# Double-buffering the transposed activations in the expert loop, and reordering the tensor engine's work inside a pair of experts

A Trainium2 kernel in raw Bass, reviewed for correctness before it was run.

## The reference

~~~python
import jax, jax.numpy as jnp
from jax import lax
import numpy as np
D_MODEL = 1024
BATCH = 1
SEQ = 256
DEPTH = 1
MEM_LEN = 256
MOBA_HEAD_DIM = 64
MOBA_HEADS = (D_MODEL // 2) // MOBA_HEAD_DIM
MOBA_WIDTH = MOBA_HEADS * MOBA_HEAD_DIM
MOBA_BLOCK = 256
MOBA_TOPK = 3
MOBA_Q_CHUNK = 16
GDN_HEAD_DIM = 128
GDN_HEADS = (D_MODEL // 2) // GDN_HEAD_DIM
GDN_WIDTH = GDN_HEADS * GDN_HEAD_DIM
GDN_CONV = 4
GDN_CHUNK = 64
MIX_WIDTH = MOBA_WIDTH + GDN_WIDTH
IN_SPLITS = [MOBA_WIDTH, MOBA_WIDTH, MOBA_WIDTH, 3 * GDN_WIDTH, GDN_WIDTH, GDN_HEADS, GDN_HEADS]
IN_PROJ_WIDTH = sum(IN_SPLITS)
XATTN_HEADS = 4
XATTN_HEAD_DIM = 128
XATTN_WIDTH = XATTN_HEADS * XATTN_HEAD_DIM
N_EXPERTS = 32
TOP_K = 4
D_FF_EXPERT = D_MODEL
SWIGLU_LIMIT = 7.0
SWIGLU_ALPHA = 1.702
MOE_BLOCK = 128
RMS_EPS = 1e-6
kernel_name = 'hybrid_moba_gdn_moe_block'
def rms_norm(x, g):
    xf = x.astype(jnp.float32)
    y = xf * lax.rsqrt(jnp.mean(xf * xf, axis=-1, keepdims=True) + RMS_EPS)
    return (y * g.astype(jnp.float32)).astype(x.dtype)
def l2norm(x):
    xf = x.astype(jnp.float32)
    return (xf * lax.rsqrt(jnp.sum(xf * xf, axis=-1, keepdims=True) + RMS_EPS)).astype(x.dtype)
def split_last(t, sizes):
    return jnp.split(t, np.cumsum(sizes)[:-1].tolist(), axis=-1)
def moba_attention(q, k, v):
    B, S, H, d = q.shape
    s_pad = -(-S // MOBA_BLOCK) * MOBA_BLOCK
    pad = ((0, 0), (0, s_pad - S), (0, 0), (0, 0))
    q, k, v = (jnp.pad(t, pad).transpose(0, 2, 1, 3) for t in (q, k, v))
    nb = s_pad // MOBA_BLOCK
    k_sel_n = min(MOBA_TOPK, nb)
    k_blk = k.reshape(B, H, nb, MOBA_BLOCK, d)
    v_blk = v.reshape(B, H, nb, MOBA_BLOCK, d)
    k_mean = jnp.mean(k_blk.astype(jnp.float32), axis=3)
    gate = jnp.einsum('bhsd,bhnd->bhsn', q.astype(jnp.float32), k_mean)
    q_blk = jnp.arange(s_pad) // MOBA_BLOCK
    past = jnp.arange(nb)[None, :] < q_blk[:, None]
    gate = jnp.where(past[None, None], gate, -jnp.inf)
    _, sel_idx = lax.top_k(gate, k_sel_n)
    sel_valid = jnp.arange(k_sel_n)[None, :] < q_blk[:, None]
    scale = d ** -0.5
    b_ix = jnp.arange(B)[:, None, None, None]
    h_ix = jnp.arange(H)[None, :, None, None]
    def chunk_attend(c):
        start = c * MOBA_Q_CHUNK
        q_c = lax.dynamic_slice_in_dim(q, start, MOBA_Q_CHUNK, axis=2)
        sel_c = lax.dynamic_slice_in_dim(sel_idx, start, MOBA_Q_CHUNK, axis=2)
        valid_c = lax.dynamic_slice_in_dim(sel_valid, start, MOBA_Q_CHUNK, axis=0)
        blk = start // MOBA_BLOCK
        k_own = lax.dynamic_index_in_dim(k_blk, blk, axis=2, keepdims=False)
        v_own = lax.dynamic_index_in_dim(v_blk, blk, axis=2, keepdims=False)
        k_g = k_blk[b_ix, h_ix, sel_c]
        v_g = v_blk[b_ix, h_ix, sel_c]
        s_sel = jnp.einsum('bhqd,bhqkjd->bhqkj', q_c, k_g).astype(jnp.float32) * scale
        s_sel = jnp.where(valid_c[None, None, :, :, None], s_sel, -jnp.inf)
        s_sel = s_sel.reshape(B, H, MOBA_Q_CHUNK, k_sel_n * MOBA_BLOCK)
        q_pos = start + jnp.arange(MOBA_Q_CHUNK)
        k_pos = blk * MOBA_BLOCK + jnp.arange(MOBA_BLOCK)
        s_own = jnp.einsum('bhqd,bhjd->bhqj', q_c, k_own).astype(jnp.float32) * scale
        s_own = jnp.where((k_pos[None, :] <= q_pos[:, None])[None, None], s_own, -jnp.inf)
        p = jax.nn.softmax(jnp.concatenate([s_sel, s_own], axis=-1), axis=-1).astype(v.dtype)
        p_sel = p[..., :k_sel_n * MOBA_BLOCK].reshape(B, H, MOBA_Q_CHUNK, k_sel_n, MOBA_BLOCK)
        p_own = p[..., k_sel_n * MOBA_BLOCK:]
        return (jnp.einsum('bhqkj,bhqkjd->bhqd', p_sel, v_g)
                + jnp.einsum('bhqj,bhjd->bhqd', p_own, v_own))
    out = lax.map(chunk_attend, jnp.arange(s_pad // MOBA_Q_CHUNK))
    out = out.transpose(1, 0, 3, 2, 4).reshape(B, s_pad, H, d)
    return out[:, :S]
def causal_short_conv(x, w):
    S = x.shape[1]
    xp = jnp.pad(x, ((0, 0), (GDN_CONV - 1, 0), (0, 0)))
    return sum(w[j] * xp[:, j:j + S] for j in range(GDN_CONV))
def gated_delta_rule(q, k, v, g, beta):
    B, S, H, dk = q.shape
    dv = v.shape[-1]
    out_dtype = v.dtype
    C = GDN_CHUNK
    N = S // C
    f32 = jnp.float32
    def to_chunks(t):
        t = jnp.moveaxis(t.astype(f32), 2, 1)
        return t.reshape(B, H, N, C, *t.shape[3:])
    q, k, v, g, beta = (to_chunks(t) for t in (q, k, v, g, beta))
    q = q * dk ** -0.5
    g = jnp.cumsum(g, axis=-1)
    idx = jnp.arange(C)
    causal = idx[:, None] >= idx[None, :]
    strict = idx[:, None] > idx[None, :]
    decay = jnp.exp(jnp.where(causal, g[..., :, None] - g[..., None, :], -jnp.inf))
    k_beta = k * beta[..., None]
    a_strict = jnp.where(strict, jnp.einsum('bhnid,bhnjd->bhnij', k_beta, k) * decay, 0.0)
    rhs = jnp.concatenate([v * beta[..., None], k_beta * jnp.exp(g)[..., None]], axis=-1)
    uw = lax.linalg.triangular_solve(a_strict + jnp.eye(C, dtype=f32), rhs,
                                     left_side=True, lower=True, unit_diagonal=True)
    u, w = uw[..., :dv], uw[..., dv:]
    qk = jnp.einsum('bhnid,bhnjd->bhnij', q, k) * decay
    g_last = g[..., -1]
    q_dec = q * jnp.exp(g)[..., None]
    k_dec = k * jnp.exp(g_last[..., None] - g)[..., None]
    xs = tuple(jnp.moveaxis(t, 2, 0) for t in (u, w, qk, q_dec, k_dec, g_last))
    def step(state, inp):
        u_n, w_n, qk_n, qd_n, kd_n, gl_n = inp
        v_new = u_n - jnp.einsum('bhck,bhkv->bhcv', w_n, state)
        o_n = (jnp.einsum('bhck,bhkv->bhcv', qd_n, state)
               + jnp.einsum('bhij,bhjv->bhiv', qk_n, v_new))
        state = state * jnp.exp(gl_n)[..., None, None] + jnp.einsum('bhck,bhcv->bhkv', kd_n, v_new)
        return state, o_n
    _, o = lax.scan(step, jnp.zeros((B, H, dk, dv), f32), xs)
    o = o.transpose(1, 0, 3, 2, 4).reshape(B, S, H, dv)
    return o.astype(out_dtype)
def gated_deltanet(qkv, z, b, a, conv_w, A_log, dt_bias, norm_g):
    B, S, _ = qkv.shape
    qkv = jax.nn.silu(causal_short_conv(qkv, conv_w))
    q, k, v = (t.reshape(B, S, GDN_HEADS, GDN_HEAD_DIM) for t in jnp.split(qkv, 3, axis=-1))
    q, k = l2norm(q), l2norm(k)
    beta = jax.nn.sigmoid(b.astype(jnp.float32))
    g = -jnp.exp(A_log.astype(jnp.float32)) * jax.nn.softplus(a.astype(jnp.float32) + dt_bias.astype(jnp.float32))
    o = gated_delta_rule(q, k, v, g, beta)
    o = rms_norm(o, norm_g) * jax.nn.silu(z).reshape(B, S, GDN_HEADS, GDN_HEAD_DIM)
    return o.reshape(B, S, GDN_WIDTH)
def parallel_mixer(h, w_in, conv_w, A_log, dt_bias, gdn_norm_g, moba_norm_g, w_out):
    B, S, _ = h.shape
    proj = h @ w_in
    mq, mk, mv, gqkv, gz, gb, ga = split_last(proj, IN_SPLITS)
    heads = lambda t: t.reshape(B, S, MOBA_HEADS, MOBA_HEAD_DIM)
    o_moba = moba_attention(heads(mq), heads(mk), heads(mv)).reshape(B, S, MOBA_WIDTH)
    o_moba = rms_norm(o_moba, moba_norm_g)
    o_gdn = gated_deltanet(gqkv, gz, gb, ga, conv_w, A_log, dt_bias, gdn_norm_g)
    return jnp.concatenate([o_moba, o_gdn], axis=-1) @ w_out
def memory_cross_attention(h, m, w_q, w_kv, w_o):
    B, S, _ = h.shape
    M = m.shape[1]
    q = (h @ w_q).reshape(B, S, XATTN_HEADS, XATTN_HEAD_DIM)
    k, v = (t.reshape(B, M, XATTN_HEADS, XATTN_HEAD_DIM) for t in jnp.split(m @ w_kv, 2, axis=-1))
    s = jnp.einsum('bshd,bmhd->bhsm', q, k).astype(jnp.float32) * XATTN_HEAD_DIM ** -0.5
    p = jax.nn.softmax(s, axis=-1).astype(v.dtype)
    o = jnp.einsum('bhsm,bmhd->bshd', p, v).reshape(B, S, XATTN_WIDTH)
    return o @ w_o
def moe_ffn(h, router_w, router_b, w_gate_up, b_gate_up, w_down, b_down):
    B, S, D = h.shape
    T = B * S
    hf = h.reshape(T, D)
    logits = (hf @ router_w + router_b).astype(jnp.float32)
    top_logits, top_idx = lax.top_k(logits, TOP_K)
    gates = jax.nn.softmax(top_logits, axis=-1).astype(h.dtype)
    n_rows = T * TOP_K
    flat_e = top_idx.reshape(-1)
    flat_tok = jnp.arange(n_rows, dtype=jnp.int32) // TOP_K
    flat_gate = gates.reshape(-1)
    order = jnp.argsort(flat_e)
    e_sorted = flat_e[order]
    counts = jnp.bincount(flat_e, length=N_EXPERTS)
    padded = (counts + MOE_BLOCK - 1) // MOE_BLOCK * MOE_BLOCK
    group_start = jnp.cumsum(counts) - counts
    padded_end = jnp.cumsum(padded)
    padded_start = padded_end - padded
    dest = padded_start[e_sorted] + (jnp.arange(n_rows) - group_start[e_sorted])
    n_blocks = -(-n_rows // MOE_BLOCK) + N_EXPERTS
    R = n_blocks * MOE_BLOCK
    row_tok = jnp.zeros((R,), jnp.int32).at[dest].set(flat_tok[order])
    row_gate = jnp.zeros((R,), h.dtype).at[dest].set(flat_gate[order])
    block_expert = jnp.minimum(
        jnp.searchsorted(padded_end, jnp.arange(n_blocks) * MOE_BLOCK, side='right'), N_EXPERTS - 1)
    x_rows = hf[row_tok].reshape(n_blocks, MOE_BLOCK, D)
    def expert_block(args):
        xb, e = args
        gu = xb @ w_gate_up[e] + b_gate_up[e]
        gate, up = gu[..., :D_FF_EXPERT], gu[..., D_FF_EXPERT:]
        gate = jnp.minimum(gate, SWIGLU_LIMIT)
        up = jnp.clip(up, -SWIGLU_LIMIT, SWIGLU_LIMIT)
        act = (up + 1.0) * gate * jax.nn.sigmoid(SWIGLU_ALPHA * gate)
        return act @ w_down[e] + b_down[e]
    y_rows = lax.map(expert_block, (x_rows, block_expert))
    y = jnp.zeros_like(hf).at[row_tok].add(y_rows.reshape(R, D) * row_gate[:, None])
    return y.reshape(B, S, D)
def setup_inputs(seed: int = 0) -> dict:
    key = jax.random.key(seed)
    ks = jax.random.split(key, 32)
    f32 = jnp.float32
    nrm = lambda k, shape, s: jax.random.normal(k, shape, f32) * s
    gain = lambda k, n: 1.0 + 0.01 * jax.random.normal(k, (DEPTH, n), f32)
    L = DEPTH
    dt = jnp.exp(jax.random.uniform(ks[6], (L, GDN_HEADS), f32, np.log(1e-3), np.log(1e-1)))
    return {
        'x': nrm(ks[0], (BATCH, SEQ, D_MODEL), 1.0),
        'mem': nrm(ks[1], (BATCH, MEM_LEN, D_MODEL), 1.0),
        'norm_mix_g': gain(ks[2], D_MODEL),
        'w_in': nrm(ks[3], (L, D_MODEL, IN_PROJ_WIDTH), D_MODEL ** -0.5),
        'gdn_conv_w': nrm(ks[4], (L, GDN_CONV, 3 * GDN_WIDTH), GDN_CONV ** -0.5),
        'gdn_A_log': jnp.log(jax.random.uniform(ks[5], (L, GDN_HEADS), f32, 1.0, 16.0)),
        'gdn_dt_bias': dt + jnp.log(-jnp.expm1(-dt)),
        'gdn_norm_g': gain(ks[7], GDN_HEAD_DIM),
        'moba_norm_g': gain(ks[8], MOBA_WIDTH),
        'w_out': nrm(ks[9], (L, MIX_WIDTH, D_MODEL), MIX_WIDTH ** -0.5),
        'norm_xattn_g': gain(ks[10], D_MODEL),
        'norm_mem_g': gain(ks[11], D_MODEL),
        'xattn_w_q': nrm(ks[12], (L, D_MODEL, XATTN_WIDTH), D_MODEL ** -0.5),
        'xattn_w_kv': nrm(ks[13], (L, D_MODEL, 2 * XATTN_WIDTH), D_MODEL ** -0.5),
        'xattn_w_o': nrm(ks[14], (L, XATTN_WIDTH, D_MODEL), XATTN_WIDTH ** -0.5),
        'norm_ffn_g': gain(ks[15], D_MODEL),
        'router_w': nrm(ks[16], (L, D_MODEL, N_EXPERTS), D_MODEL ** -0.5),
        'router_b': nrm(ks[17], (L, N_EXPERTS), 0.01),
        'w_gate_up': nrm(ks[18], (L, N_EXPERTS, D_MODEL, 2 * D_FF_EXPERT), D_MODEL ** -0.5),
        'b_gate_up': nrm(ks[19], (L, N_EXPERTS, 2 * D_FF_EXPERT), 0.01),
        'w_down': nrm(ks[20], (L, N_EXPERTS, D_FF_EXPERT, D_MODEL), D_FF_EXPERT ** -0.5),
        'b_down': nrm(ks[21], (L, N_EXPERTS, D_MODEL), 0.01),
        'final_norm_g': 1.0 + 0.01 * jax.random.normal(ks[22], (D_MODEL,), f32),
    }
def reference(x, mem, norm_mix_g, w_in, gdn_conv_w, gdn_A_log, gdn_dt_bias, gdn_norm_g,
              moba_norm_g, w_out, norm_xattn_g, norm_mem_g, xattn_w_q, xattn_w_kv, xattn_w_o,
              norm_ffn_g, router_w, router_b, w_gate_up, b_gate_up, w_down, b_down, final_norm_g):
    for l in range(DEPTH):
        x = x + parallel_mixer(rms_norm(x, norm_mix_g[l]), w_in[l], gdn_conv_w[l], gdn_A_log[l],
                               gdn_dt_bias[l], gdn_norm_g[l], moba_norm_g[l], w_out[l])
        x = x + memory_cross_attention(rms_norm(x, norm_xattn_g[l]), rms_norm(mem, norm_mem_g[l]),
                                       xattn_w_q[l], xattn_w_kv[l], xattn_w_o[l])
        x = x + moe_ffn(rms_norm(x, norm_ffn_g[l]), router_w[l], router_b[l], w_gate_up[l],
                        b_gate_up[l], w_down[l], b_down[l])
    return rms_norm(x, final_norm_g)
_drawn_inputs = setup_inputs
def setup_inputs(seed=0):
    import zlib
    import numpy as np
    out = dict(_drawn_inputs(seed))
    spreads = {}
    factors = {'gdn_norm_g': 5.091,
     'moba_norm_g': 2.737,
     'norm_xattn_g': 8.0,
     'norm_mem_g': 8.0,
     'b_gate_up': 64.0,
     'b_down': 64.0,
     'final_norm_g': 180.434,
     'norm_ffn_g': 8.0,
     'router_b': 27.005}
    for name, (base, spread) in spreads.items():
        noise = np.random.default_rng([zlib.crc32(name.encode()), seed]).standard_normal(out[name].shape)
        drawn = base * np.exp(spread * noise) if base else spread * noise
        out[name] = __import__('jax').numpy.asarray(drawn.astype(out[name].dtype))
    for name, factor in factors.items():
        out[name] = (out[name] * factor).astype(out[name].dtype)
    return out
~~~

## The kernel before

This version passed the check below.

Parts that the change does not touch are left out, as marked.

~~~python
from contextlib import ExitStack
import numpy as np
import concourse.bass as bass
from concourse import mybir
F32 = mybir.dt.float32
BF16 = mybir.dt.bfloat16
I32 = mybir.dt.int32
U32 = mybir.dt.uint32
ALU = mybir.AluOpType
ACT = mybir.ActivationFunctionType
AX = mybir.AxisListType
P = 128
HALF = 64
D_MODEL = 1024
SEQ = 256
TILES = SEQ // P
KB = D_MODEL // P
GH = 4
MH = 8
MHD = 64
LEVELS = 6
E = 32
TOPK = 4
SLOTS = 64
PASSES = SEQ // SLOTS
PAIRS = E // 2
RING = 6
SLOT = 4096
PAIR_CHUNKS = 12
PLACES = [1, 2, 3, 4, 5, 6, 7, 8, 0]
TURN_PAIRS = 3
TURN_USES = TURN_PAIRS * PAIR_CHUNKS // len(PLACES)
TURNS = (PAIRS - 1 - TURN_PAIRS) // TURN_PAIRS
EPS = 1e-6
NEG = -1.0e30
LIMIT = 7.0
GATHER_BANK, GATED_BANK, GATE_BANK, UP_BANK, ACT_T_BANK, Y_BANK = (0, 5), 6, (1, 3), (2, 4), (0, 5), 6
COMBINE_BANK = {1: 1, 0: 3}
ALPHA = 1.702
W_ORDER = ["gdn_k", "gdn_q", "gdn_v", "mem_k", "moba_v", "moba_q", "moba_k", "gdn_z", "mem_v",
           "out_a", "out_b", "x_q", "x_o"]
PRE = len(W_ORDER)
ROWS = {"mix": 0, "mem": 8, "xattn": 16, "ffn": 24, "moba": 32, "gdn": 36, "conv": 37}
N_ROWS = 37 + 4 * 12
EARLY = [("const_cols", 3), ("x_T0", 0), ("x_T1", 1), ("gdn_k", 2), ("gdn_ba", 3), ("gdn_q", 0), ("mem_T0", 1),
         ("tok_k", 3), ("mem_T1", 2), ("gdn_v", 3), ("tok_q", 1), ("cum_g", 2), ("row_g", 0), ("mem_k", 2),
         ("k_T", 1), ("q_T", 0), ("kk", 1), ("qk", 0), ("tok_v", 3)]
MIDDLE = ["moba_v.0", "swap1", "moba_v.1", "solve_T1", "moba_v.2", "swap2", "moba_v.3", "solve_T2",
# ... lines 49 to 54 left out
LATE = ["mix_out0", "mix_out1", "x_hT0", "x_q0", "x_hT1", "x_q1", "x_score0", "x_score1", "x_probs_T0", "x_pv0",
        "x_out0", "x_probs_T1", "x_pv1", "x_out1", "f_T0", "logits0", "f_T1", "logits1", "slots", "count"]
def lay_out_jobs():
    jobs, chain = list(EARLY), 1
    for name in MIDDLE:
        base, _, quarter = name.partition(".")
        if quarter:
            if quarter == "0":
                jobs.append((base, 3))
        elif base.startswith(("score", "probs_T", "pv")):
            jobs.append((base, 2))
        else:
            jobs.append((base, chain % 2))
            chain += 1
    jobs += [(name, (n + 2) % 4) for n, name in enumerate(LATE)]
# ... lines 70 to 74 left out
JOBS = lay_out_jobs()
def bass_hybrid_block(nc, x, mem, norm_mix_g, w_in, gdn_conv_w, gdn_A_log, gdn_dt_bias, gdn_norm_g,
                      moba_norm_g, w_out, norm_xattn_g, norm_mem_g, xattn_w_q, xattn_w_kv, xattn_w_o,
                      norm_ffn_g, router_w, router_b, w_gate_up, b_gate_up, w_down, b_down, final_norm_g, out):
    with ExitStack() as ctx:
        sems = {}
        def S(name):
            if name not in sems:
                sems[name] = ctx.enter_context(nc.semaphore(name))
            return sems[name]
        ring = ctx.enter_context(nc.sbuf_tensor("ring", [P, RING * SLOT], F32))
        work = ctx.enter_context(nc.sbuf_tensor("work", [P, 27136], F32))
        small = ctx.enter_context(nc.sbuf_tensor("small", [P, 1440], F32))
        def area(at, *dims):
# ... lines 89 to 94 left out
            return v
        X, HT, M1, M2, M3, TOK, ZZ = 0, 2048, 4096, 8192, 10240, 13312, 16384
        QKT, MQ, MK, MV, OM, KM, VM, PP, PT = 17408, 18432, 20480, 21504, 22528, 23552, 24576, 25600, 26368
        x_sb = area(X, TILES, D_MODEL)
        hT = area(HT, KB, SEQ)
        oT = area(HT, KB, SEQ)
        mem_sb = area(M1, TILES, D_MODEL)
        memT = area(M1 + 2048, KB, SEQ)
        a_mat = area(M1, 8, P)
        ba_parts = area(KM, SEQ)
        w_ba = area(PT, KB, 32)
        level_l = area(M1 + 1024, 8, P)
        inv = area(M3, 8, P)
        inv_T = area(TOK, 8, P)
        decay_T = area(MK, 8, P)
        decay = area(OM, 8, P)
        u_sb = area(M1, 8, P)
        w_T = area(M1 + 1024, 8, P)
        square = area(M2, 16, P)
        g_rep = area(M2, 8, P)
        kbg = area(M2, 8, P)
        k_dec = area(M2 + 1024, 8, P)
        xn = area(M3, TILES, D_MODEL)
        conv = area(M3, 12, SEQ)
        k_T = area(M3, 8, P)
        q_T = area(M3 + 1024, 8, P)
        swap = area(M3 + 2048, 8, P)
        state = area(M3 + 2048, 4, P)
        o_tmp = area(M3 + 2560, 4, P)
        tok = area(TOK, 24, P)
        tok_k, tok_q, tok_v = tok[:, 0:8, :], tok[:, 8:16, :], tok[:, 16:24, :]
        o_gdn = tok_q
        rows = area(ZZ, P)
        z_sb = area(ZZ, 8, P)
        qk_T = area(QKT, 8, P)
        mq_T = area(MQ, 4, SEQ)
        mk_T = area(MK, 4, SEQ)
        mv_sb = area(MV, TILES, 512)
        o_moba = area(OM, TILES, 512)
        km_T = area(KM, 4, SEQ)
        vm_sb = area(VM, TILES, 512)
        m_p = area(PP, 2, 384)
        m_pT = area(PT, 2, 384)
        xq_T = area(MK, 4, SEQ)
        x_p = [area(M2, 4, SEQ), area(M2 + 1024, 4, SEQ)]
        x_pT = area(M1, 8, SEQ)
        bias_raw = area(TOK, 3072)
        bias_hi = work[:, MV:MV + 1536].bitcast(BF16)
        bias_mid = work[:, PP:PP + 1536].bitcast(BF16)
        split = [work[:, MQ + 1024 * s:MQ + 1024 * s + 1024].bitcast(BF16).rearrange("p (a b) -> p a b", b=D_MODEL)
                 for s in range(3)]
        remainder = area(M2, TILES, D_MODEL)
        xg_T = [area(M3 + 512 * s, KB, SLOTS) for s in range(2)]
        act_T = area(M3 + 1024, 4, P)
        gate_sb = area(M3 + 1536, 512)
        up_sb = area(M3 + 2048, 512)
        sig_sb = area(M3 + 2560, 512)
        y_sb = area(HT, 2, 512)
        g_T = area(HT + 1024, 2, SEQ)
        pick_gated = area(HT + 1536, TILES, 3 * SLOTS)
        pick = [work[:, HT + 1920 + 64 * s:HT + 1984 + 64 * s].bitcast(BF16).rearrange("p (a b) -> p a b", b=SLOTS)
                for s in range(2)]
        extra = {6: area(TOK, SLOT), 7: area(M1, SLOT), 8: area(MV + 1536, SLOT)}
        final_gain = area(M2, D_MODEL)
        square_junk = area(M2 + D_MODEL, 2, 512)
        half_of = lambda t, h: x_sb[:, t, 512 * h:512 * h + 512]
        at = [0]
        def tiny(n, dt=F32):
            w = n if dt == F32 or dt == I32 or dt == U32 else (n + 1) // 2
            v = small[:, at[0]:at[0] + w]
            at[0] += w
            return v if dt == F32 else v.bitcast(dt)
        ident = tiny(P)
        cols = tiny(N_ROWS)
        tri = tiny(P)
        causal = tiny(384, BF16).rearrange("p (a b) -> p a b", b=P)
        level_mask = tiny(LEVELS * P, BF16).rearrange("p (a b) -> p a b", b=P)
        fold = tiny(32)
        iota_s = tiny(SLOTS)
        ffn_gain = tiny(KB)
        before = tiny(P, BF16)
        ones = tiny(P, BF16)
        ss, rstd = tiny(TILES), tiny(TILES)
        mem_ss, mem_rstd = tiny(TILES), tiny(TILES)
        sum16, r16 = tiny(16), tiny(16)
        half_ss, half_bias = sum16[:, 0:4], sum16[:, 4:6]
        a_log, dt_bias = tiny(GH), tiny(GH)
# ... lines 182 to 212 left out
        def idx_tiles():
            b = M2
            return (work[:, b:b + 128].bitcast(I32), work[:, b + 128:b + 129].bitcast(I32),
                    work[:, b + 256:b + 384].bitcast(I32), work[:, b + 384:b + 390].bitcast(I32),
                    work[:, b + 400:b + 406].bitcast(I32), area(b + 512, P), area(b + 640, 6), area(b + 650, 6))
        ps = ctx.enter_context(nc.psum_tensor("ps", [P, 4096], F32))
        def bank(b):
            return ps[:, 512 * b:512 * b + 512]
        def pair(name):
# ... lines 222 to 272 left out
        def _(sp):
# ... lines 274 to 289 left out
            for n, name in enumerate(W_ORDER):
# ... lines 291 to 296 left out
                if n == 0:
# ... lines 298 to 302 left out
                    for t in range(TILES):
                        sp.dma_start(mem_sb[:, t, :], mem[0, t * P:(t + 1) * P, :]) \
                            .then_inc(S(f"mem_loaded{t}"), 16)
            def load_pair(i, chunk, turned, pieces=False):
                gu = [w_gate_up[0, bass.ds(2 * i + k, 1)].rearrange("e (c p j) n -> p (e c) (j n)", p=P, j=2)
                      for k in range(2)]
                dn = [w_down[0, bass.ds(2 * i + k, 1)].rearrange("e (c p j) n -> p (e c) (j n)", p=P, j=4)
                      for k in range(2)]
                for c in range(PAIR_CHUNKS):
# ... lines 312 to 322 left out
                    if pieces and c == PAIR_CHUNKS - 1:
                        for b in range(4):
                            landed = S(f"slot_loaded{s}" if b == 3 else f"piece_loaded{b}")
                            sp.dma_start(dst[:, D_MODEL * b:D_MODEL * (b + 1)],
                                         src[:, D_MODEL * b:D_MODEL * (b + 1)]).then_inc(landed, 16)
                        continue
                    sp.dma_start(dst, src).then_inc(S(f"slot_loaded{s}"), 16)
# ... lines 330 to 350 left out
        def _(pool):
# ... lines 352 to 355 left out
            nc.gpsimd.iota(p_row, pattern=[[1, P]], base=0, channel_multiplier=0)
            nc.gpsimd.iota(p_col, pattern=[[0, 1]], base=0, channel_multiplier=1).then_inc(S("indices_ready"), 1)
            nc.gpsimd.memset(w_ba, 0.0).then_inc(S("w_ba_zeroed"), 1)
            own(pool, nc.gpsimd.memset(tri, 1.0), "pool_step")
            own(pool, nc.gpsimd.affine_select(out=tri, in_=tri, compare_op=ALU.is_ge, fill=0.0, base=0,
                                              pattern=[[1, P]], channel_multiplier=-1), "pool_step")
            nc.gpsimd.memset(tri[0:HALF, HALF:P], 0.0).then_inc(S("tri_ready"), 1)
            own(pool, nc.gpsimd.memset(causal, 0.0), "pool_step")
            for b in (0, 2):
# ... lines 365 to 367 left out
            nc.gpsimd.iota(iota_s, pattern=[[1, SLOTS]], base=0, channel_multiplier=0,
                           allow_small_or_imprecise_dtypes=True).then_inc(S("iota_ready"), 1)
            own(pool, nc.gpsimd.memset(before, 1.0), "pool_step")
            nc.gpsimd.affine_select(out=before, in_=before, compare_op=ALU.is_gt, fill=0.0, base=0,
# ... lines 372 to 374 left out
            nc.gpsimd.iota(iota_e, pattern=[[1, E]], base=0, channel_multiplier=0,
                           allow_small_or_imprecise_dtypes=True).then_inc(S("iota_e_ready"), 1)
            pool.wait_ge(S("iota_e_ready"), 1)
            for s in range(3):
                nc.gpsimd.iota(part_no[32 * s:32 * s + 32], pattern=[[0, 1]], base=0, channel_multiplier=1,
                               allow_small_or_imprecise_dtypes=True).then_inc(S("part_no_ready"), 1)
                pool.wait_ge(S("part_no_ready"), s + 1)
        @block.scalar
        def _(act):
# ... lines 384 to 389 left out
            def evacuate(name, dst, src):
                filled(act, name)
                drain_done(nc.scalar.copy(dst, src), name)
            by_tile = lambda v, t: v[:, t:t + 1]
            def load_table(func):
# ... lines 395 to 411 left out
            act.wait_ge(S("ba_parts"), 1)
            nc.scalar.copy(ba_parts, pair("gdn_ba")[:, 0:SEQ]).then_inc(S("ba_parts_moved"), 1)
            silu_conv(0, "gdn_k")
            filled(act, "gdn_ba")
# ... lines 416 to 448 left out
            for name in MIDDLE:
                base = name.partition(".")[0]
                if name.startswith("score"):
                    moba_probs(int(name[-1]))
                elif name.startswith("probs_T"):
                    filled(act, name)
                    drain_done(nc.scalar.copy(m_pT, halves(name)[:, :, 0:384]), name)
                elif name.startswith("swap"):
                    evacuate(name, swap, blocks(name))
                elif name == "moba_v.3":
                    evacuate(base, mv_sb, halves(base))
                elif name == "moba_q.3":
                    evacuate(base, mq_T, pair(base).rearrange("p (b n) -> p b n", n=SEQ))
                elif name == "moba_k.3":
                    evacuate(base, mk_T, pair(base).rearrange("p (b n) -> p b n", n=SEQ))
                elif name == "gdn_z.3":
                    filled(act, base)
                    drain_done(nc.scalar.activation(z_sb, blocks(base), ACT.Silu), base)
                elif name == "u":
                    evacuate("u", u_sb, blocks("u"))
# ... lines 469 to 489 left out
            act.wait_ge(S("bias_loaded"), 96)
            nc.scalar.copy(bias_hi[0:96, :], bias_raw[0:96, :]).then_inc(S("bias_high"), 1)
            for t in range(TILES):
                drained(act, f"mix_out{t}")
                squares(x_sb, xn[:, t, :], ss, t, "x1_squared")
                root(by_tile(rstd, t), "x1_mean", t + 1, "x1_root")
                if t == 0:
                    act.wait_ge(S("bias_rest"), 1)
                    nc.scalar.copy(bias_mid[0:96, :], bias_raw[0:96, :]).then_inc(S("bias_mid"), 1)
                    act.wait_ge(S("bias_mid"), 1)
                    nc.scalar.copy(bias_hi[32:64, :], bias_mid[32:64, :]).then_inc(S("bias_placed"), 1)
                    act.wait_ge(S("bias_rest"), 2)
                    nc.scalar.copy(bias_hi[64:96, :], bias_raw[64:96, :]).then_inc(S("biases_ready"), 1)
            load_table(ACT.Exp)
            for t in range(TILES):
                evacuate(f"x_q{t}", xq_T[:, :, t * P:(t + 1) * P], blocks(f"x_q{t}")[:, 0:4, :])
            for t in range(TILES):
                act.wait_ge(S("x_bias_ready"), t + 1)
                filled(act, f"x_score{t}")
                sc = pair(f"x_score{t}").rearrange("p (b n) -> p b n", n=SEQ)
                for h in range(GH):
                    last = nc.scalar.activation(x_p[t][:, h, :], sc[:, h, :], ACT.Exp,
                                                bias=x_bias[:, 4 * t + h:4 * t + h + 1], scale=P ** -0.5,
                                                accum_out=x_sum[:, 4 * t + h:4 * t + h + 1])
                drain_done(last, f"x_score{t}")
            load_table(ACT.Sqrt)
            for t in range(TILES):
                evacuate(f"x_pv{t}", oT[:, 0:4, t * P:(t + 1) * P], blocks(f"x_pv{t}")[:, 0:4, :])
            def split_high(t):
                act.wait_ge(S("x2_normed"), t + 1)
                nc.scalar.copy(split[0][:, t, :], xn[:, t, :]).then_inc(S("split_high"), 1)
            def split_mid(t):
                act.wait_ge(S("split_rest"), t + 1)
                nc.scalar.copy(split[1][:, t, :], remainder[:, t, :]).then_inc(S("split_mid"), 1)
            def top_exp(t):
                act.wait_ge(S("top_bias_ready"), t + 1)
                nc.scalar.activation(top_e[:, t, 0:TOPK], top8[:, t, 0:TOPK], ACT.Exp, bias=top_bias[:, t:t + 1],
                                     accum_out=top_s[:, t:t + 1]).then_inc(S("top_exp"), 1)
            for t in range(TILES):
                drained(act, f"x_out{t}")
                squares(x_sb, xn[:, t, :], ss, t, "x2_squared")
                root(by_tile(rstd, t), "x2_mean", t + 1, "x2_root")
                if t == 0:
                    split_high(0)
            split_mid(0)
            split_high(1)
            top_exp(0)
            split_mid(1)
            top_exp(1)
            def expert(n, b):
                act.wait_ge(S("gate_clipped"), n)
                nc.scalar.activation(sig_sb, gate_sb, ACT.Sigmoid, scale=ALPHA).then_inc(S("gate_sigmoid"), 1)
                act.wait_ge(S("act_T_filled"), n + 1)
                nc.scalar.copy(act_T, bank(b).rearrange("p (b n) -> p b n", n=P)).then_inc(S("act_T_ready"), 1)
            def move_y(rows, after, name):
                act.wait_ge(S("down_filled"), after)
                nc.scalar.copy(y_sb[rows, 0, :], bank(Y_BANK)[rows]).then_inc(S(name), 1)
            def expert_pairs(base):
                with act.Fori(0, PAIRS - 1) as i:
                    expert(act.snap(base + 2 * i + 1), ACT_T_BANK[0])
                    m = act.snap(base + 2 * i + 2)
                    expert(m, ACT_T_BANK[1])
                    move_y(slice(0, P), m, "y0_ready")
                n, m = act.snap(base + E - 1), act.snap(base + E)
                expert(n, ACT_T_BANK[0])
                expert(m, ACT_T_BANK[1])
                move_y(slice(0, HALF), n, "y_early")
                move_y(slice(HALF, P), m, "y0_ready")
            act.wait_ge(S("split_low"), TILES)
            act.dma_start(final_gain, final_norm_g.partition_broadcast(P)).then_inc(S("final_gain_loaded"), 16)
            act.sem_inc(S("y0_ready"), 1)
            act.wait_ge(S("count_ready"), 1)
            most = act.value_load(count_i[0:1, 0:1], min_val=0, max_val=SEQ)
            expert_pairs(0)
            with act.If(most > SLOTS):
                with act.Fori(1, PASSES) as r:
                    with act.If(most > r * SLOTS):
                        expert_pairs(r * E)
            load_table(ACT.Sqrt)
            def half_squares(t, h, n):
                act.wait_ge(S("x3_half"), n)
                if n > 2:
                    act.wait_ge(S("x3_squared"), n - 2)
                nc.scalar.activation(square_junk[:, h, :], half_of(t, h), ACT.Square,
                                     accum_out=half_ss[:, 2 * t + h:2 * t + h + 1]).then_inc(S("x3_squared"), 1)
            def tile_root(t, n, squared):
                act.wait_ge(S("x3_bias"), n)
                act.wait_ge(S("x3_squared"), squared)
                nc.scalar.activation(by_tile(rstd, t), half_ss[:, 2 * t + 1:2 * t + 2], ACT.Sqrt,
                                     scale=1.0 / D_MODEL, bias=half_bias[:, t:t + 1]).then_inc(S("x3_root"), 1)
            half_squares(1, 0, 1)
            half_squares(1, 1, 2)
            half_squares(0, 0, 3)
            tile_root(1, 1, 2)
            half_squares(0, 1, 4)
            tile_root(0, 2, 4)
        @block.vector
        def _(v):
            def step(ins):
# ... lines 589 to 595 left out
            def tile_mean(t, tag):
                mean(ss[:, t:t + 1], rstd[:, t:t + 1], D_MODEL, f"{tag}_squared", t + 1, f"{tag}_mean")
            def tile_normed(t, tag):
                invert(rstd[:, t:t + 1], f"{tag}_root", t + 1)
# ... lines 600 to 617 left out
            gained_T("x_T1", hT, 1, "mix")
            mean(mem_ss, mem_rstd, D_MODEL, "mem_squared", TILES, "mem_mean")
            invert(mem_rstd, "mem_root")
            normalise(mem_sb, mem_sb, mem_rstd, "memn_ready")
# ... lines 622 to 684 left out
            rg = blocks("row_g")
            nc.vector.tensor_tensor(k_decay[0:HALF].unsqueeze(2), rg[0:HALF, :, HALF - 1:HALF],
                                    g_cum[0:HALF].unsqueeze(2), ALU.subtract)
            nc.vector.tensor_tensor(k_decay[HALF:P].unsqueeze(2), rg[HALF:P, :, P - 1:P],
                                    g_cum[HALF:P].unsqueeze(2), ALU.subtract)
            nc.vector.tensor_copy(e_last.rearrange("p (a b) -> p a b", b=2), rg[:, :, HALF - 1:P:HALF])
            drain_done(nc.vector.tensor_tensor(decay, rg, spread(g_cum, P), ALU.subtract), "row_g")
            drained(v, "row_g")
# ... lines 693 to 988 left out
            def add_combined(before):
                for k, t in enumerate((1, 0)):
# ... lines 991 to 994 left out
                    v.wait_ge(S("combined"), 2 * before + k + 2)
            def pair_of_experts(r, i, before, n, m, last, open_ended=False):
                v.wait_ge(S("gated_T_filled"), before + 1)
                nc.vector.tensor_copy(g_T, bank(GATED_BANK).rearrange("p (a b) -> p a b", b=SEQ)) \
# ... lines 999 to 1004 left out
                if last:
                    v.wait_ge(S("down_filled"), n)
                    nc.vector.tensor_copy(y_sb[HALF:P, 1, :], bank(Y_BANK + 1)[HALF:P]).then_inc(S("y_early"), 1)
                rows_left = slice(0, HALF) if last else slice(0, P)
                v.wait_ge(S("down_filled"), m)
                nc.vector.tensor_copy(y_sb[rows_left, 1, :], bank(Y_BANK + 1)[rows_left]).then_inc(S("y_ready"), 1)
                if not open_ended:
                    add_combined(before)
# ... lines 1013 to 1017 left out
            def move_slots(r):
                v.wait_ge(S("expert_stepped"), PAIRS * r + PAIRS)
                nc.vector.tensor_scalar(slot_m, slot_m, float(SLOTS), None, ALU.subtract) \
                    .then_inc(S("slots_moved"), 1)
            def expert_pass(r, before_gates, first_one=False):
                first = E * r
                nc.vector.memset(expert_no[0:96], 0.0).then_inc(S("expert_reset"), 1)
# ... lines 1025 to 1075 left out
        def _(pe):
# ... lines 1077 to 1288 left out
            def x_query(t, between):
# ... lines 1290 to 1293 left out
                for b in range(4):
                    for k in range(KB):
                        last = nc.tensor.matmul(blocks(name)[:, b, :], wv[:, k, b * P:(b + 1) * P],
                                                hT[:, k, t * P:(t + 1) * P], start=(k == 0), stop=(k == KB - 1))
                    if b == 2:
# ... lines 1299 to 1315 left out
            def x_pv(t):
# ... lines 1317 to 1319 left out
                for h in range(GH):
                    for mt in range(TILES):
                        last = nc.tensor.matmul(blocks(name)[:, h, :], vm_sb[:, mt, h * P:(h + 1) * P],
                                                x_pT[:, 2 * h + mt, t * P:(t + 1) * P],
                                                start=(mt == 0), stop=(mt == TILES - 1))
                fill_done(last, name)
            def x_out(t, between):
                name = f"x_out{t}"
                wv = weights("x_o").rearrange("p (k n) -> p k n", n=D_MODEL)
                take(pe, name)
                drained(pe, f"x_pv{t}")
                for n in range(2 * GH):
                    half, h = n // GH, n % GH
                    if n in between:
                        between[n](1)
                    last = nc.tensor.matmul(halves(name)[:, half, :], oT[:, h, t * P:(t + 1) * P],
                                            wv[:, h, 512 * half:512 * half + 512],
                                            start=(h == 0), stop=(h == GH - 1))
# ... lines 1338 to 1340 left out
            def router_logits(t):
# ... lines 1342 to 1344 left out
                for k in range(KB):
                    last = nc.tensor.matmul(pair(name)[:, 0:E], hT[:, k, t * P:(t + 1) * P], router_sb[:, k, :],
                                            start=(k == 0), stop=(k == KB - 1))
                fill_done(last, name)
# ... lines 1349 to 1375 left out
            mm(pair("slots")[:, 0:E], before, chosen_b[:, 0, :])
            nc.tensor.matmul(pair("slots")[:, E:2 * E], ones, chosen_b[:, 0, :], start=True, stop=False)
            fill_done(nc.tensor.matmul(pair("slots")[:, E:2 * E], before, chosen_b[:, 1, :],
                                       start=False, stop=True), "slots")
            take(pe, "count")
            for t in range(TILES):
                last = nc.tensor.matmul(pair("count")[:, 0:E], ones, chosen_b[:, t, :],
                                        start=(t == 0), stop=(t == TILES - 1))
            fill_done(last, "count")
# ... lines 1385 to 1387 left out
            def gather(k, n):
                dst = bank(GATHER_BANK[k])
                for b in range(KB):
                    for s in range(3):
                        for t in range(TILES):
                            last = nc.tensor.matmul(dst[:, SLOTS * b:SLOTS * b + SLOTS],
                                                    split[s][:, t, 2 * P * (b // 2) + b % 2:2 * P * (b // 2 + 1):2],
                                                    pick[k][:, t, :],
                                                    start=(s == 0 and t == 0), stop=(s == 2 and t == TILES - 1))
                last.then_inc(S("gather_filled"), 1)
            low, high = slice(0, HALF), slice(HALF, P)
            def chunk_landed(s, use, turned16):
                pe.wait_ge(S(f"slot_loaded{s}"), turned16 + 16 * (use + 1))
                return place(s)
            def gate_up(k, chunk, turned16):
                for q, (b, p) in enumerate(((GATE_BANK[k], low), (GATE_BANK[k], high),
                                            (UP_BANK[k], low), (UP_BANK[k], high))):
                    nc.tensor.matmul(bank(b)[p], choose[0:96, k, :], bias_hi[0:96, 512 * q:512 * q + 512],
                                     start=True, stop=False)
                for c in range(4):
                    s, use = chunk(4 * k + c)
                    w = chunk_landed(s, use, turned16).rearrange("p (k n) -> p k n", n=2 * D_MODEL)
                    for kk in range(2):
                        kb = 2 * c + kk
                        for q, (b, p) in enumerate(((GATE_BANK[k], low), (GATE_BANK[k], high),
                                                    (UP_BANK[k], low), (UP_BANK[k], high))):
                            last = nc.tensor.matmul(bank(b)[p], xg_T[k][:, kb, :], w[:, kk, 512 * q:512 * q + 512],
                                                    start=False, stop=(kb == KB - 1))
                    if c < 3:
                        last.then_inc(S(f"slot_free{s}"), 1)
                last.then_inc(S("gate_up_filled"), 1)
                return s
            def gate_up_done(n, s):
                pe.wait_ge(S("gate_up_filled"), n)
                pe.sem_inc(S(f"slot_free{s}"), 1)
            def act_turned(k, n):
                pe.wait_ge(S("act_ready"), n)
                for b in range(4):
                    last = turn("", bank(ACT_T_BANK[k])[:, P * b:P * b + P], up_sb[:, b:512:4])
                last.then_inc(S("act_T_filled"), 1)
            def down_bias(k):
                places = ((0, low), (1, high)) if k == 0 else ((0, high), (1, low))
                for q, (y, p) in enumerate(places):
                    nc.tensor.matmul(bank(Y_BANK + y)[p], choose[0:96, k, :],
                                     bias_hi[0:96, 2048 + 512 * q:2560 + 512 * q], start=True, stop=False)
            def down(k, c, chunk, turned16, pieces=False):
                places = ((0, low), (1, high)) if k == 0 else ((0, high), (1, low))
                s, use = chunk(8 + 2 * k + c)
                if not pieces:
                    chunk_landed(s, use, turned16)
                w = place(s).rearrange("p (k n) -> p k n", n=D_MODEL)
                for b in range(4):
                    if pieces and b < 3:
                        pe.wait_ge(S(f"piece_loaded{b}"), 16)
                    elif pieces:
                        chunk_landed(s, use, turned16)
                    for q, (y, p) in enumerate(places):
                        last = nc.tensor.matmul(bank(Y_BANK + y)[p], act_T[:, b, HALF * c:HALF * c + HALF],
                                                w[:, b, 512 * q:512 * q + 512],
                                                start=False, stop=(c == 1 and b == 3))
                if c == 1:
                    last.then_inc(S("down_filled"), 1)
                else:
                    last.then_inc(S(f"slot_free{s}"), 1)
                return s
            def down_done(n, s):
                pe.wait_ge(S("down_filled"), n)
                pe.sem_inc(S(f"slot_free{s}"), 1)
            def combine(t, q, rows, start, stop):
                return nc.tensor.matmul(bank(COMBINE_BANK[t] + q), g_T[rows, q, P * t:P * t + P], y_sb[rows, q, :],
                                        start=start, stop=stop)
            def pair_of_experts(r, i, before, n, m, chunk, turned16, final=False, pieces=False):
                pe.wait_ge(S("gathered"), E * r + 2 * i + 1)
                pe.wait_ge(S("expert_chosen"), E * r + 2 * i + 2)
                pe.wait_ge(S("combined"), 2 * before + 1)
                s = gate_up(0, chunk, turned16)
                pe.wait_ge(S("gated_picked"), PAIRS * r + i + 1)
                pe.wait_ge(S("y0_ready"), before + 1)
                pe.wait_ge(S("y_ready"), before + 1)
                for o in range(2):
                    for t in range(TILES):
                        last = turn("", bank(GATED_BANK)[:, SEQ * o + P * t:SEQ * o + P * t + P],
                                    pick_gated[:, t, HALF * o:HALF * o + P])
                last.then_inc(S("gated_T_filled"), 1)
                gate_up_done(n, s)
                pe.wait_ge(S("gathered"), E * r + 2 * i + 2)
                s = gate_up(1, chunk, turned16)
                act_turned(0, n)
                gate_up_done(m, s)
                pe.wait_ge(S("gated_T_ready"), before + 1)
                down_bias(0)
                pe.wait_ge(S("act_T_ready"), n)
                down(0, 0, chunk, turned16)
                s = down(0, 1, chunk, turned16)
                act_turned(1, m)
                down_bias(1)
                down_done(n, s)
                pe.wait_ge(S("act_T_ready"), m)
                down(1, 0, chunk, turned16)
                if final:
                    pe.wait_ge(S("y_early"), 2 * r + 2)
                    for t in (1, 0):
                        combine(t, 0, low, True, False)
                        combine(t, 1, high, True, False)
                s = down(1, 1, chunk, turned16, pieces)
                down_done(m, s)
                for t in (1, 0):
                    if t == 1:
                        pe.wait_ge(S("y0_ready"), before + 2)
                    if final:
                        if t == 1:
                            pe.wait_ge(S("y_ready"), before + 2)
                        combine(t, 0, high, False, True)
                        last = combine(t, 1, low, False, True)
                    else:
                        combine(t, 0, slice(0, P), True, True)
                        if t == 1:
                            pe.wait_ge(S("y_ready"), before + 2)
                        last = combine(t, 1, slice(0, P), True, True)
                    last.then_inc(S("combine_filled"), 1)
                if not final:
                    pe.wait_ge(S("picked"), PAIRS * r + i + 2)
                    gather(0, 0)
                    gather(1, 0)
            def begin_pass(r):
                pe.wait_ge(S("picked"), PAIRS * r + 1)
                gather(0, 0)
                gather(1, 0)
            def first_pass():
                begin_pass(0)
                drained(pe, "count")
                pe.wait_ge(S("count_ready"), 1)
                pe.wait_ge(S("biases_ready"), 1)
                pair_of_experts(0, 0, 0, 1, 2, lambda c: first_pass_chunk(0, c), 0)
                with pe.Fori(0, TURNS) as rev:
                    turned16 = pe.snap(rev * (16 * TURN_USES))
                    for q in range(1, TURN_PAIRS + 1):
                        i = pe.snap(rev * TURN_PAIRS + q)
                        pair_of_experts(0, i, i, pe.snap(2 * i + 1), pe.snap(2 * i + 2),
                                        lambda c: first_pass_chunk(q, c), turned16)
                for i in range(PAIRS - TURN_PAIRS, PAIRS):
                    pair_of_experts(0, i, i, 2 * i + 1, 2 * i + 2, lambda c: first_pass_chunk(i, c), 0,
                                    final=(i == PAIRS - 1), pieces=(i == PAIRS - 1))
            def later_pass(r):
                begin_pass(r)
                done = pe.snap((r - 1) * PAIRS)
                with pe.Fori(0, PAIRS - 1) as i:
                    pair_of_experts(r, i, pe.snap(r * PAIRS + i), pe.snap(r * E + 2 * i + 1),
                                    pe.snap(r * E + 2 * i + 2), later_pass_chunk, pe.snap(done * 32 + 32 * i))
                i = PAIRS - 1
                pair_of_experts(r, i, pe.snap(r * PAIRS + i), pe.snap(r * E + 2 * i + 1), pe.snap(r * E + 2 * i + 2),
                                later_pass_chunk, pe.snap(done * 32 + 32 * i), final=True)
            pe.sem_inc(S("act_T_filled"), 1)
            first_pass()
# ... lines 1542 to 1546 left out
_INS = ["x", "mem", "norm_mix_g", "w_in", "gdn_conv_w", "gdn_A_log", "gdn_dt_bias", "gdn_norm_g", "moba_norm_g",
        "w_out", "norm_xattn_g", "norm_mem_g", "xattn_w_q", "xattn_w_kv", "xattn_w_o", "norm_ffn_g", "router_w",
        "router_b", "w_gate_up", "b_gate_up", "w_down", "b_down", "final_norm_g"]
_OUTS = [((1, SEQ, D_MODEL), "float32")]
def kernel(**inputs):
    import concourse.bacc as bacc
    from concourse.bass_utils import run_bass_kernel_spmd
    nc = bacc.Bacc("TRN2", target_bir_lowering=False, num_devices=1)
    arrays, args = {}, []
    for name in _INS:
        a = np.ascontiguousarray(inputs[name])
        arrays[f"in_{name}"] = a
        args.append(nc.dram_tensor(f"in_{name}", a.shape, mybir.dt.from_np(a.dtype), kind="ExternalInput").ap())
    for i, (shape, dtype) in enumerate(_OUTS):
        args.append(nc.dram_tensor(f"out_{i}", shape, mybir.dt.from_np(np.dtype(dtype)), kind="ExternalOutput").ap())
# ... lines 1562 to 1565 left out
~~~

## The change

The transposed SwiGLU activations get one buffer per expert of a pair, so the tensor engine can turn the second expert's activations before it finishes the first expert's down projection. The scalar engine's PSUM copy for the second expert then runs under the remaining down matmuls. The second buffer takes scratch space that is otherwise idle until the closing norm. In the final pair, the early half of the combine moves behind the last down projection and joins the combine loop for each tile.

~~~diff
--- before.py
+++ after.py
@@ -144,9 +144,9 @@
         split = [work[:, MQ + 1024 * s:MQ + 1024 * s + 1024].bitcast(BF16).rearrange("p (a b) -> p a b", b=D_MODEL)
                  for s in range(3)]
         remainder = area(M2, TILES, D_MODEL)
         xg_T = [area(M3 + 512 * s, KB, SLOTS) for s in range(2)]
-        act_T = area(M3 + 1024, 4, P)
+        act_T = [area(M3 + 1024, 4, P), area(M2 + D_MODEL, 4, P)]
         gate_sb = area(M3 + 1536, 512)
         up_sb = area(M3 + 2048, 512)
         sig_sb = area(M3 + 2560, 512)
         y_sb = area(HT, 2, 512)
@@ -535,25 +535,25 @@
             split_high(1)
             top_exp(0)
             split_mid(1)
             top_exp(1)
-            def expert(n, b):
+            def expert(n, k):
                 act.wait_ge(S("gate_clipped"), n)
                 nc.scalar.activation(sig_sb, gate_sb, ACT.Sigmoid, scale=ALPHA).then_inc(S("gate_sigmoid"), 1)
                 act.wait_ge(S("act_T_filled"), n + 1)
-                nc.scalar.copy(act_T, bank(b).rearrange("p (b n) -> p b n", n=P)).then_inc(S("act_T_ready"), 1)
+                nc.scalar.copy(act_T[k], bank(ACT_T_BANK[k]).rearrange("p (b n) -> p b n", n=P)).then_inc(S("act_T_ready"), 1)
             def move_y(rows, after, name):
                 act.wait_ge(S("down_filled"), after)
                 nc.scalar.copy(y_sb[rows, 0, :], bank(Y_BANK)[rows]).then_inc(S(name), 1)
             def expert_pairs(base):
                 with act.Fori(0, PAIRS - 1) as i:
-                    expert(act.snap(base + 2 * i + 1), ACT_T_BANK[0])
+                    expert(act.snap(base + 2 * i + 1), 0)
                     m = act.snap(base + 2 * i + 2)
-                    expert(m, ACT_T_BANK[1])
+                    expert(m, 1)
                     move_y(slice(0, P), m, "y0_ready")
                 n, m = act.snap(base + E - 1), act.snap(base + E)
-                expert(n, ACT_T_BANK[0])
-                expert(m, ACT_T_BANK[1])
+                expert(n, 0)
+                expert(m, 1)
                 move_y(slice(0, HALF), n, "y_early")
                 move_y(slice(HALF, P), m, "y0_ready")
             act.wait_ge(S("split_low"), TILES)
             act.dma_start(final_gain, final_norm_g.partition_broadcast(P)).then_inc(S("final_gain_loaded"), 16)
@@ -1441,9 +1441,9 @@
                         pe.wait_ge(S(f"piece_loaded{b}"), 16)
                     elif pieces:
                         chunk_landed(s, use, turned16)
                     for q, (y, p) in enumerate(places):
-                        last = nc.tensor.matmul(bank(Y_BANK + y)[p], act_T[:, b, HALF * c:HALF * c + HALF],
+                        last = nc.tensor.matmul(bank(Y_BANK + y)[p], act_T[k][:, b, HALF * c:HALF * c + HALF],
                                                 w[:, b, 512 * q:512 * q + 512],
                                                 start=False, stop=(c == 1 and b == 3))
                 if c == 1:
                     last.then_inc(S("down_filled"), 1)
@@ -1477,22 +1477,22 @@
                 pe.wait_ge(S("gated_T_ready"), before + 1)
                 down_bias(0)
                 pe.wait_ge(S("act_T_ready"), n)
                 down(0, 0, chunk, turned16)
+                act_turned(1, m)
                 s = down(0, 1, chunk, turned16)
-                act_turned(1, m)
                 down_bias(1)
                 down_done(n, s)
                 pe.wait_ge(S("act_T_ready"), m)
                 down(1, 0, chunk, turned16)
-                if final:
-                    pe.wait_ge(S("y_early"), 2 * r + 2)
-                    for t in (1, 0):
-                        combine(t, 0, low, True, False)
-                        combine(t, 1, high, True, False)
                 s = down(1, 1, chunk, turned16, pieces)
                 down_done(m, s)
                 for t in (1, 0):
+                    if final:
+                        if t == 1:
+                            pe.wait_ge(S("y_early"), 2 * r + 2)
+                        combine(t, 0, low, True, False)
+                        combine(t, 1, high, True, False)
                     if t == 1:
                         pe.wait_ge(S("y0_ready"), before + 2)
                     if final:
                         if t == 1:
~~~

## The check

The check is the build for the chip, then a run in the instruction-level simulator with its race detector on. The run must end, and the outputs must be finite and agree with the reference within bounds. The ways it can end:

A. it passes
B. a data race: two accesses to the same memory (SBUF, PSUM or DRAM) that nothing orders, a PSUM bank conflict among them
C. a semaphore race: a wait that different increments can meet, or an increment or clear that is not ordered with a wait and can change what the wait sees
D. deadlock or hang: instructions wait on each other for ever, whether the build finds the cycle, the simulator stops, or the run times out
E. NaN or inf turns up in an output or on the way
F. wrong values: finite, but they differ from the reference by more than the check allows
G. a read of memory that was never written or still holds another tile's data, or an access out of bounds
H. the build refuses the kernel: no space, an operand or instruction that the hardware rules do not allow, or a check of the builder such as low-precision accumulation
I. the chip stops the program with an error

## The review, before the run

**Where the second buffer lies.** `area(M2 + D_MODEL, 4, P)` covers work columns 9216 to 9728.
- `final_gain` covers 8192 to 9216, `extra[7]` ends at 8192 and `xg_T` starts at 10240. None of these overlaps it.
- It does overlap `remainder[:, 1, :]`, `x_p[1]` and `square_junk[:, 0, :]`, so each of those needs an ordering.

**Against `remainder`.** The vector engine writes and reads it, and ACT reads it in `split_mid(1)`. ACT executes `act.wait_ge(S("split_low"), TILES)` before `expert_pairs(0)`. The low split needs the mid split, so every user of `remainder` has finished. `x_p[1]` died earlier, before `remainder` itself was written.

**Against `square_junk`.** The last PE reads of `act_T[1]` are in `down(1, 1)`. The combine matmuls follow in PE order and raise `combine_filled`. The vector engine adds the result, and `half_squares` then waits on `x3_half`. This is ordered.

**WAR on `act_T[0]`.** ACT overwrites it after `act_T_filled >= n + 1`. The next pair's `act_turned(0, n)` raises that, after both of this pair's `down(0, *)` in PE order.

**WAR on `act_T[1]`.** The next write waits on the next pair's `act_turned(1, m)`, after this pair's `down(1, *)` and `down_done(m, s)`. The old order needed `down(0, 1)` ahead of the second turn because both shared one buffer. That need is gone.

**RAW.** PE waits `act_T_ready` n before `down(0, 0)` and m before `down(1, 0)`. ACT increments once per expert, in order. The m copy cannot precede the n wait, because `act_turned(1, m)` is issued after it.

**Bank 5.** The turn writes it after `gathered >= E*r + 2*i + 2`, so the gather has been evacuated. ACT reads bank 5 while PE writes banks 6 and 7. The next `gather(1, 0)` comes after PE has waited `act_T_ready` m.

**Single `up_sb`.** First pair, n=1, m=2: the initial `sem_inc` makes `act_T_filled` 1, the first turn 2 and the second 3. ACT waits for 2 and 3. PE waits `act_ready` m before the second turn.

**Deadlock.** PE now waits `act_ready` m before `down(0, 1)`. That needs `gate_up(1)`, the sigmoid for m and ACT's copy for n, all already issued or enabled. It would hang only if the vector engine waited on `down_filled` n before activating m. The visible waits on `down_filled` come after lines 999 to 1004, which are not shown.

**Final pair.** `down_filled` can now reach m before ACT and the vector engine take their n copies.
- The waits are `>=` and the increments come from one engine in order.
- Those copies read bank 6 low and bank 7 high while `down(1, 1)` writes bank 6 high and bank 7 low. These are different quadrants, and the same overlap already existed with `down(1, 0)`.
- `y_early` gets two increments per pass, and PE waits `2 * r + 2`.
- Nothing that fills `y_early` needs the combine, so there is no cycle.

**Combine accumulation.** Tile 1 uses banks 1 and 2, tile 0 uses banks 3 and 4. Each bank sees one `start=True` then one `stop=True`, with no other group between. Gate and up in those banks have been consumed by `act_ready` m. The addends and their order within each bank are unchanged.

**Row groups.** For tile 0, a low-row and a high-row matmul now hit the same bank with one matmul between them. The Trainium skill's PSUM page says different row tiles writing one bank at once collide on silicon. PE's in-order completion should satisfy the simulator.

**Shapes and initialisation.** The copy fills all 4×128 columns of `act_T[k]`, and the list indices match k everywhere shown.

**Least trust.** The reuse of M2 + 1024, because lines 182 to 212 and the hidden vector code might hold another user. The visible area table shows none alive during the expert loop.

A 86%, B 6%, C 1%, D 3%, E 0.5%, F 1.5%, G 1%, H 0.5%, I 0.5%

Forecast: A

## The result

The version failed with a data race.

~~~text
PsumBankConflict: PSUM bank conflict (core 0): PE WRITE(ps) and the earlier PE WRITE(ps) both use PSUM bank 1, partitions 0-31, and nothing orders them: the earlier instruction is PE instruction #4338 and engine PE is only synchronized with PE instructions through #4337. PSUM collision: two Tensor Engine matmuls from different row tiles (stationary operands at SBUF partitions 0 and 64, tiling mode 64x128) write the same PSUM bank quadrant (partitions 0-127 and 0-127) without ordering. The PE array runs different row tiles of one tiling mode concurrently; on trn2 this is NRT error 1004 (PSUM_COLLISION) at 4 or more fp32 columns per matmul and silently wrong sums at 1-2 columns. Order the two with a semaphore wait, or put them on different banks. (neuron-cc's scheduler fences such pairs, in a pass concourse does not run; Tile serializes the accesses to each PSUM bank.)
Prior Instruction I-4768 :  PE Matmult wait:S[y_early]>=2 out=[dt.float32@ps_set+512:[[4096, 128], [1, 512]]] in=[dt.float32@work_set+2048:[[27136, 64], [1, 512]], dt.float32@work_set+3200:[[27136, 64], [1, 128]]] start_tensor_calc=True stop_tensor_calc=False tile_size=(64, 128) tile_position=(0, 0) 
Current Instruction I-4772 :  PE Matmult wait:S[y_ready]>=17 out=[dt.float32@ps_set+512:[[4096, 128], [1, 512]]] in=[dt.float32@work_set+1738752:[[27136, 64], [1, 512]], dt.float32@work_set+1739904:[[27136, 64], [1, 128]]] start_tensor_calc=False stop_tensor_calc=True tile_size=(64, 128) tile_position=(64, 0) 
~~~

## The repair

A later version passed the same check. Against the failing version:

~~~diff
--- before.py
+++ after.py
@@ -1480,36 +1480,29 @@
                 down(0, 0, chunk, turned16)
                 act_turned(1, m)
                 s = down(0, 1, chunk, turned16)
                 down_bias(1)
                 down_done(n, s)
                 pe.wait_ge(S("act_T_ready"), m)
                 down(1, 0, chunk, turned16)
                 s = down(1, 1, chunk, turned16, pieces)
                 down_done(m, s)
+                if final:
+                    pe.wait_ge(S("y_early"), 2 * r + 2)
+                    combine(1, 0, low, True, False)
+                    combine(1, 1, high, True, False).then_inc(S("combine_begun"), 1)
+                    pe.wait_ge(S("combine_begun"), r + 1)
                 for t in (1, 0):
-                    if final:
+                    parts = ((0, high), (1, low)) if final and t == 1 else ((0, slice(0, P)), (1, slice(0, P)))
+                    for q, rows in parts:
                         if t == 1:
-                            pe.wait_ge(S("y_early"), 2 * r + 2)
-                        combine(t, 0, low, True, False)
-                        combine(t, 1, high, True, False)
-                    if t == 1:
-                        pe.wait_ge(S("y0_ready"), before + 2)
-                    if final:
-                        if t == 1:
-                            pe.wait_ge(S("y_ready"), before + 2)
-                        combine(t, 0, high, False, True)
-                        last = combine(t, 1, low, False, True)
-                    else:
-                        combine(t, 0, slice(0, P), True, True)
-                        if t == 1:
-                            pe.wait_ge(S("y_ready"), before + 2)
-                        last = combine(t, 1, slice(0, P), True, True)
+                            pe.wait_ge(S("y_ready" if q else "y0_ready"), before + 2)
+                        last = combine(t, q, rows, not (final and t == 1), True)
                     last.then_inc(S("combine_filled"), 1)
                 if not final:
                     pe.wait_ge(S("picked"), PAIRS * r + i + 2)
                     gather(0, 0)
                     gather(1, 0)
             def begin_pass(r):
                 pe.wait_ge(S("picked"), PAIRS * r + 1)
                 gather(0, 0)
                 gather(1, 0)
~~~

## Why

The fault is in the final pair's combine, in the first pass: `pair_of_experts(..., final=True)` with r=0, i=before=15, n=31, m=32. The new buffer plays no part.

**The two instructions.**
- I-4768 waits `S[y_early]>=2`, which is `2 * r + 2`. It writes `ps` from column 512, the start of bank 1. Its inputs start at work columns 2048 (`y_sb`, q=0) and 3200 (`g_T` at 3072, plus 128 for t=1), on 64 partitions at tile position (0, 0). It is `combine(1, 0, low, True, False)`.
- I-4772 waits `S[y_ready]>=17`, which is `before + 2`. It writes the same bank. Its inputs are at 64·27136 + 2048 = 1738752 and 64·27136 + 3200 = 1739904, tile position (64, 0). It is `combine(1, 0, high, False, True)`.

Each matmul has a 64-row stationary operand, one at partition 0 and one at 64. Both write all 128 partitions of bank 1. They are different row tiles of mode 64x128, which the message says run concurrently.

**What ordered them before.** The early halves for both tiles were issued before `down(1, 1)`. That call's last matmul increments `down_filled`, and `down_done(m, s)` then executes `pe.wait_ge(S("down_filled"), n)` with 32 as its argument. PE thereby waited for one of its own matmuls issued after the early combines, so they were known to be finished before any late half was issued.

**What the change did.** The early halves now come after `down_done(m, s)`. The remaining waits do not concern them:
- `y0_ready` is raised by ACT after `down_filled` reaches m.
- `y_ready` is raised by the vector engine after `v.wait_ge(S("down_filled"), m)`.

Both can be met while the early combine is in flight. Hence the tool finds the earlier write at PE #4338 and PE synchronised only through #4337.

By the same reading, tile 1's bank 2 and tile 0's banks 3 and 4 also have a low and a high matmul with no completion wait between them. The run stopped at bank 1, so those are not run.

**The repair.**
- `combine(1, 1, high, True, False).then_inc(S("combine_begun"), 1)` followed by `pe.wait_ge(S("combine_begun"), r + 1)` makes PE wait for a matmul issued after `combine(1, 0, low, True, False)`. PE matmuls complete in order, so the wait covers banks 1 and 2. One increment per pass matches `r + 1`.
- Tile 0 is no longer split. `parts` gives it `slice(0, P)` for both q, so banks 3 and 4 each get one full-row matmul with `start` true, and no second row tile.

This is a cure: the wait is on real completion, and for tile 0 the conflicting pair no longer exists.

The repair also merges the two branches into one loop and chooses the wait by q, so a final tile 1 no longer waits for `y_ready` before its bank 1 matmul. That has no bearing on the conflict.

The repair leaves `act_T = [...]` and the earlier `act_turned(1, m)` as they were. The repaired version passed with both, so neither causes a failure under this check.

Moving the early combines back before `down(1, 1)`, with the new buffer kept, should also work; that combination is not run.

## On a chip

It can do harm: the Trainium skill's page on PSUM reports that two tensor-engine writes from different row tiles of one mode into one bank and quadrant raise error 1004 at four or more fp32 columns, and these matmuls write 512. Whether these two would really overlap in time is not shown, since a matmul on the second one's row tile and two semaphore waits stand between them.

## The review in hindsight

The review reached the right hazard and then dismissed it: "PE's in-order completion should satisfy the simulator." It had just stated that different row tiles writing one bank at once collide on silicon, and it assumed without a line of code that in-order completion separates them. Two matmuls can complete in order and still be in flight together, so order of completion is not a fence.

It also confined the concern to tile 0, as if the `y0_ready` and `y_ready` waits protected tile 1. Tracing them would have shown otherwise: `move_y` waits only on `down_filled`, and the vector engine raises `y_ready` before `add_combined`. Neither depends on the early combine. The failure was in tile 1.

The decisive question was what the moved block used to sit in front of. The old order had `down(1, 1)` and `down_done(m, s)` between the halves, and `down_done` contains `pe.wait_ge(S("down_filled"), n)`, a wait by PE on its own completion. Under "Combine accumulation" the review checked start and stop flags and addend order, but not this lost wait. It then placed its least trust in M2 + 1024, which the repaired version keeps.

## What to carry to other kernels

When a matmul contraction is split by rows into one PSUM bank, look for a completion wait between the parts: matmuls on different row tiles of one mode can run at the same time, and program order on the tensor engine does not separate them. Before moving such a block, list the same-engine waits it used to stand in front of, because a wait written for another purpose may have been the only fence. A wait on another engine's semaphore helps only if that engine's increment depends on the completion of the earlier matmul or of a matmul issued after it. If a tile does not need the split, one full-row matmul removes the pair.
